# A change to a kernel

A Trainium2 kernel in Tile. Each change is traced through the code before it is run; then its result is given, and at the end why.

## The inputs

From the reference program:

~~~python
D_MODEL = 1024
BATCH = 1
SEQ = 256
DEPTH = 2
CHUNK = 128
EPS = 1e-6
A_GROUPS = 4
A_GROUP_DIM = 128
A_WIDTH = A_GROUPS * A_GROUP_DIM
B_HEADS = 4
B_KEY_DIM = 64
B_VAL_DIM = 128
B_QK_WIDTH = B_HEADS * B_KEY_DIM
B_V_WIDTH = B_HEADS * B_VAL_DIM
B_GATE_RANK = 16
B_GATE_NORMALIZER = 16.0
EVEN_SPLITS = (A_WIDTH, A_WIDTH, B_QK_WIDTH, B_QK_WIDTH, B_GATE_RANK, B_V_WIDTH, B_V_WIDTH)
EVEN_IN = sum(EVEN_SPLITS)
EVEN_MIX_WIDTH = A_WIDTH + B_V_WIDTH
C_HEADS = 16
C_HEAD_DIM = 64
C_WIDTH = C_HEADS * C_HEAD_DIM
ODD_SPLITS = (C_WIDTH, C_WIDTH, C_WIDTH, C_WIDTH, C_HEADS)
ODD_IN = sum(ODD_SPLITS)
D_FF_DENSE = 2816
N_EXPERTS = 8
TOP_K = 2
D_FF_EXPERT = 3584
N_EVEN = (DEPTH + 1) // 2
N_ODD = DEPTH // 2
kernel_name = "hybrid_gmlp_gla_fox_moe_trunk"
_drawn_inputs = setup_inputs
def setup_inputs(seed: int = 0) -> dict:
    key = jax.random.key(seed)
    ks = iter(jax.random.split(key, 32))
    f32 = jnp.float32
    def nrm(shape, scale):
        return jax.random.normal(next(ks), shape, f32) * scale
    def gain(shape):
        return 1.0 + 0.05 * jax.random.normal(next(ks), shape, f32)
    d = D_MODEL
    return {
        "x": jax.random.normal(next(ks), (BATCH, SEQ, d), f32),
        "even_norm_mix": gain((N_EVEN, d)),
        "even_w_in": nrm((N_EVEN, d, EVEN_IN), d ** -0.5),
        "even_gate_up": nrm((N_EVEN, B_GATE_RANK, B_QK_WIDTH), B_GATE_RANK ** -0.5),
        "even_gate_bias": nrm((N_EVEN, B_QK_WIDTH), 0.1),
        "even_w_s": nrm((N_EVEN, A_GROUPS, CHUNK, CHUNK), CHUNK ** -0.5),
        "even_b_s": 1.0 + 0.1 * jax.random.normal(next(ks), (N_EVEN, A_GROUPS, CHUNK), f32),
        "even_ln_g": gain((N_EVEN, A_WIDTH)),
        "even_ln_b": nrm((N_EVEN, A_WIDTH), 0.02),
        "even_head_g": gain((N_EVEN, B_HEADS, B_VAL_DIM)),
        "even_w_o": nrm((N_EVEN, EVEN_MIX_WIDTH, d), EVEN_MIX_WIDTH ** -0.5),
        "even_norm_ffn": gain((N_EVEN, d)),
        "even_ffn_w1": nrm((N_EVEN, d, D_FF_DENSE), d ** -0.5),
        "even_ffn_w3": nrm((N_EVEN, d, D_FF_DENSE), d ** -0.5),
        "even_ffn_w2": nrm((N_EVEN, D_FF_DENSE, d), D_FF_DENSE ** -0.5),
        "odd_norm_mix": gain((N_ODD, d)),
        "odd_w_in": nrm((N_ODD, d, ODD_IN), d ** -0.5),
        "odd_forget_bias": 2.0 + 0.5 * jax.random.normal(next(ks), (N_ODD, C_HEADS), f32),
        "odd_q_g": gain((N_ODD, C_HEAD_DIM)),
        "odd_k_g": gain((N_ODD, C_HEAD_DIM)),
        "odd_w_o": nrm((N_ODD, C_WIDTH, d), C_WIDTH ** -0.5),
        "odd_norm_ffn": gain((N_ODD, d)),
        "odd_router": nrm((N_ODD, d, N_EXPERTS), d ** -0.5),
        "odd_exp_w1": nrm((N_ODD, N_EXPERTS, d, D_FF_EXPERT), d ** -0.5),
        "odd_exp_w3": nrm((N_ODD, N_EXPERTS, d, D_FF_EXPERT), d ** -0.5),
        "odd_exp_w2": nrm((N_ODD, N_EXPERTS, D_FF_EXPERT, d), D_FF_EXPERT ** -0.5),
        "final_norm": gain((d,)),
    }
def setup_inputs(seed=0):
    import zlib
    import numpy as np
    out = dict(_drawn_inputs(seed))
    spreads = {}
    factors = {'even_ln_b': 3.491, 'odd_q_g': 4.599, 'odd_k_g': 4.676}
    for name, (base, spread) in spreads.items():
        noise = np.random.default_rng([zlib.crc32(name.encode()), seed]).standard_normal(out[name].shape)
        drawn = base * np.exp(spread * noise) if base else spread * noise
        out[name] = __import__('jax').numpy.asarray(drawn.astype(out[name].dtype))
    for name, factor in factors.items():
        out[name] = (out[name] * factor).astype(out[name].dtype)
    return out
~~~

## The kernel

This version passes the check below. Parts that the changes do not touch are left out, as marked.

~~~python
import numpy as np
from contextlib import ExitStack
import concourse.bass as bass
import concourse.tile as tile
from concourse import mybir
from concourse.bass import ds
F32 = mybir.dt.float32
F32R = mybir.dt.float32r
BF16 = mybir.dt.bfloat16
U32 = mybir.dt.uint32
I32 = mybir.dt.int32
AF = mybir.ActivationFunctionType
OP = mybir.AluOpType
AX = mybir.AxisListType
D = 1024
EPS = 1e-6
RAW_A, RAW_B, SPB = 5, 9, 4
SP_EVEN, SP_FFN = 1, 1
ND = 4
AT = (7, 12)
NT = ((), (0, 2))
RAW_ORDER = (7, 0, 2, 1, 3, 6, 4, 5, 8)
LEVELS = (64, 32, 16, 8, 4, 2, 1)
C_TRI, C_STRICT, C_ONES, C_IOTA, C_EI, C_N = 0, 128, 256, 384, 512, 520
E_U, E_LM, E_N = 0, 1152, 1152 + 448
def shape_constants():
# ... lines 27 to 34 left out
    for i, m in enumerate(LEVELS):
        b = (t // (2 * m)) * 2 * m + m - 1
        u[i if i < 4 else i + 1] = np.where(t > b, (p > b) & (p <= t), (p > t) & (p <= b))
        s = p
        r = np.arange(64)[None, :]
        tt = (r // m) * 2 * m + m + r % m
# ... lines 41 to 47 left out
def body(tc, A, out):
    nc = tc.nc
    V, S, T, G = nc.vector, nc.scalar, nc.tensor, nc.gpsimd
    ctx = ExitStack()
    with ctx:
        perm = ctx.enter_context(tc.tile_pool(name="perm", bufs=1))
        rawp = ctx.enter_context(tc.tile_pool(name="rawp", bufs=RAW_A))
        sp = ctx.enter_context(tc.tile_pool(name="sp", bufs=SPB))
        sm = ctx.enter_context(tc.tile_pool(name="sm", bufs=2))
        psum = ctx.enter_context(tc.tile_pool(name="psum", bufs=1, space=bass.MemoryType.PSUM))
        def P_mm():
            return psum.tile([128, 512], F32, name="mm", tag="mm", bufs=4)
        def P_tr():
            return psum.tile([128, 512], F32, name="tr", tag="tr", bufs=2)
        def P_y():
            return psum.tile([128, 512], F32, name="y", tag="y", bufs=2)
        big = ctx.enter_context(tc.tile_pool(name="big", bufs=1))
        x = perm.tile([128, 2, D], F32, name="x")
        xsrc = A["x"].rearrange("o (a p) d -> p (o a) d", p=128)
        ident = perm.tile([128, 128], F32, name="ident")
# ... lines 68 to 70 left out
        nhalf = perm.tile([128, 16], F32, name="nhalf")
        G.memset(nhalf, -0.5)
        cst = perm.tile([128, C_N], F32, name="cst")
        rr = perm.tile([128, 8, 8], F32, name="rr")
        small = perm.tile([128, 3], F32, name="small")
# ... lines 76 to 79 left out
        def bcast(ap, n):
            return bass.AP(tensor=ap.tensor, offset=ap.offset, ap=[[0, 128], [1, n]])
        def gain(ap, eng=None):
            g = sm.tile([128, D], F32, name="gain", tag="gain", bufs=1)
            (eng or nc.gpsimd).dma_start(g, bcast(ap, D))
            return g
        gains = []
        class Slot:
            def __init__(self, pool, tag):
                self.pool, self.tag = pool, tag
            def tile(self, shape, dtype, name, tag):
                return self.pool.tile(shape, dtype, name=name, tag=self.tag)
        raws = [rawp] * RAW_A
        count, once = [0], {}
        def raw_tile(k, n):
            src = once.pop(count[0], None)
            if src is None:
                src = raws[count[0] % len(raws)]
                count[0] += 1
            r = src.tile([128, 2048], F32, name="raw", tag="raw")
            return r[:, :k * n].rearrange("p (k n) -> p k n", k=k)
        def load(ap, fine=False):
            k, n = ap.shape[1], ap.shape[2]
            step = min(k, 2048 // n)
            res = []
            for k0 in range(0, k, step):
                r = raw_tile(step, n)
                m = 1 if fine else step
                for j in range(0, step, m):
                    nc.sync.dma_start(r[:, j:j + m], ap[:, k0 + j:k0 + j + m])
                res.append(r)
            return res
        def whole():
            return tuple(sp.tile([128, 1024], F32R, name=n, tag=n) for n in ("wh", "wl"))
        def extra(pool, tag):
            def pair():
                t = pool.tile([128, 2, 1024], F32R, name="w", tag=tag)
                return t[:, 0], t[:, 1]
            return pair
        pairs, turn_of = [], [0]
        def phase(*more):
            pairs[:] = [whole] * SPB + list(more)
            turn_of[0] = 0
        def pair():
            turn_of[0] += 1
            return pairs[(turn_of[0] - 1) % len(pairs)]()
# ... lines 126 to 139 left out
        def mm3(ps, a, w, start, stop):
            T.matmul(ps, a[0], w[0], start=start, stop=False)
            T.matmul(ps, a[0], w[1], start=False, stop=False)
            mm_last[:] = [T.matmul(ps, a[1], w[0], start=False, stop=stop).ins]
        mm_last = []
        def wcols(ap, c0, n):
            return ap[:, c0:c0 + n].rearrange("(k p) n -> p k n", p=128)
        def rstd_of(ss, n, scale):
            m = sm.tile([128, 16], F32, name="m", tag="ms")
            V.tensor_scalar(m[:, :n], ss, scale, EPS, op0=OP.mult, op1=OP.add)
            r = sm.tile([128, 16], F32, name="r", tag="rstd")
            G.tensor_tensor(r[:, :n], m[:, :n], nhalf[:, :n], op=OP.pow)
            return r
        def rstd_log(ss, n, scale):
            m = sm.tile([128, 16], F32, name="m", tag="ms")[:, :n]
            V.tensor_scalar(m, ss, scale, EPS, op0=OP.mult, op1=OP.add)
            r = sm.tile([128, 16], F32, name="r", tag="rstd")
# ... lines 157 to 159 left out
            t = sm.tile([128, 16], F32, name="t", tag="rt")[:, :n]
# ... lines 161 to 164 left out
            return r
        def to_T(src, n, dst_h, dst_l, d0):
            pt = P_tr()
            for j in range(n):
                T.transpose(pt[:, j * 128:(j + 1) * 128], src[:, j * 128:(j + 1) * 128], ident)
            pv = pt[:, :n * 128].rearrange("p (j t) -> p j t", j=n)
            hv, lv = dst_h[:, d0:d0 + n], dst_l[:, d0:d0 + n]
            a = S.activation(hv, pv, AF.Copy)
            return a, V.tensor_sub(lv, pv, hv.bitcast(F32))
        def rms(tt, g, after=None, h=None):
            if h is None:
                h = sm.tile([128, D], F32, name="h", tag="h")
            ss = sm.tile([128, 1], F32, name="ss", tag="ss")
            S.activation(h, x[:, tt], AF.Square, accum_out=ss)
            if after is None:
                r = rstd_of(ss, 1, 1.0 / D)
            else:
                with tc.issue_after(after.ins):
                    r = rstd_of(ss, 1, 1.0 / D)
            for c in range(2):
                cs = slice(c * 512, (c + 1) * 512)
                yield c, h, V.scalar_tensor_tensor(h[:, cs], x[:, tt, cs], r[:, 0:1], g[:, cs],
                                                   op0=OP.mult, op1=OP.mult)
        def norm_T(g):
            hh = perm.tile([128, 8, 256], F32R, name="hTh", tag="hTh")
            hl = perm.tile([128, 8, 256], F32R, name="hTl", tag="hTl")
            after = None
            for tt in range(2):
                ts = slice(tt * 128, (tt + 1) * 128)
                for half, h, after in rms(tt, g, after):
                    if not mm_last:
                        to_T(h[:, half * 512:(half + 1) * 512], 4, hh[:, :, ts], hl[:, :, ts], half * 4)
                yield hh, hl
                if mm_last:
                    with tc.issue_after(mm_last[-1]):
                        for half in range(2):
                            to_T(h[:, half * 512:(half + 1) * 512], 4, hh[:, :, ts], hl[:, :, ts], half * 4)
                yield hh, hl
        def tsl(a, k, tt):
            return (a[0][:, k, tt * 128:(tt + 1) * 128], a[1][:, k, tt * 128:(tt + 1) * 128])
        later = []
        def flush():
            while later:
                later.pop(0)()
        def proj_g(aT, src, sink, n=512, tt_outer=False):
            w = split(load(src))
            K = len(w)
            ps = [P_mm(), P_mm()]
            if tt_outer:
                order = [(k, tt) for tt in range(2) for k in range(K)]
            else:
                order = [(k, tt) for k in range(K) for tt in range(2)]
            for i, (k, tt) in enumerate(order):
                mm3(ps[tt][:, :n], tsl(aT, k, tt), w[k], k == 0, k == K - 1)
                if k == K - 1:
                    sink(tt, ps[tt][:, :n])
                if i == 5:
                    flush()
                yield
        def proj_T_g(aT, rs, sink, nb=4):
            w = split(rs)
            ps = [P_mm() for _ in range(nb)]
            for k in range(8):
                for j in range(nb):
                    wh, wl = (w[k][i][:, j * 128:(j + 1) * 128] for i in range(2))
                    o = ps[j][:, :256]
                    T.matmul(o, wh, aT[0][:, k], start=k == 0, stop=False)
                    T.matmul(o, wh, aT[1][:, k], start=False, stop=False)
                    T.matmul(o, wl, aT[0][:, k], start=False, stop=k == 7)
                    if k == 7:
                        sink(j, o)
                    if j % 2 == 1:
                        yield
        def drain(g):
            for _ in g:
                pass
        def weave(mains, side):
            wait = 0
            for m in mains:
                for _ in m:
                    while side is not None and wait <= 0:
                        wait = next(side, None)
                        if wait is None:
                            side = None
                    wait = (wait or 0) - 1
            if side is not None:
                drain(side)
        def proj(*a, **k):
            drain(proj_g(*a, **k))
        def proj_T(*a, **k):
            drain(proj_T_g(*a, **k))
        def logsig(pool, dst, z, n, bias=0.0):
            p = z.shape[0]
            a = pool.tile([p, n], F32, name="lsa") if hasattr(pool, "tile") else pool[:, 0]
            S.activation(a, z, AF.Abs, bias=bias)
            S.activation(a, a, AF.Exp, scale=-1.0)
            S.activation(a, a, AF.Ln, bias=1.0)
            if isinstance(bias, float):
                V.scalar_tensor_tensor(dst, z, 0.0, a, op0=OP.min, op1=OP.subtract)
            else:
                b = pool[:, 1]
                V.tensor_scalar(b, z, bias, 0.0, op0=OP.add, op1=OP.min)
                V.tensor_sub(dst, b, a)
        def add_x(tt, c0, n, ps):
            V.tensor_add(x[:, tt, c0:c0 + n], x[:, tt, c0:c0 + n], ps)
        def out_proj(mixT, src, norm):
            for c in range(2):
                g = proj_g(mixT, wcols(src, c * 512, 512),
                           lambda tt, ps, c=c: add_x(tt, c * 512, 512, ps), tt_outer=True)
                for i, _ in enumerate(g):
                    if c == 1 and i in AT:
                        next(norm)
            return next(norm, None)
        last_silu = None
        def gated(ps1, ps3, n, pool=None):
            nonlocal last_silu
            s1 = (pool or sm).tile([128, 512], F32, name="s1", tag="s1", bufs=2)[:, :n]
            last_silu = S.activation(s1, ps1, AF.Silu)
            V.tensor_mul(s1, ps3, s1)
            return s1
        def dense_ffn(aT, fp, norm0, norm):
            w1, w3, w2 = (A[f"even_ffn_w{i}"][0] for i in (1, 3, 2))
            F = w1.shape[1]
            fs = [(0, F % 512)] * (F % 512 > 0) + [(f0, 512) for f0 in range(F % 512, F, 512)]
            def turn(s1, n):
                res = []
                for tt in range(2):
                    fh = fp.tile([128, 4, 128], F32R, name="fh", tag="fh", bufs=2)
                    fl = fp.tile([128, 4, 128], F32R, name="fl", tag="fl", bufs=2)
                    to_T(s1[tt], n // 128, fh, fl, 0)
                    res.append((fh, fl))
                return res
            def down(f0, n, fT, norm=None):
                w = split(load(w2[f0:f0 + n].rearrange("(k p) n -> p k n", p=128)))
                K = n // 128
                for tt in range(2):
                    y = [P_y(), P_y()]
                    for k in range(K):
                        for c in range(2):
                            mm3(y[c], (fT[tt][0][:, k], fT[tt][1][:, k]),
                                tuple(q[:, c * 512:(c + 1) * 512] for q in w[k]), k == 0, k == K - 1)
                        if norm is not None and k in NT[tt]:
                            hT = next(norm)
                    for c in range(2):
                        add_x(tt, c * 512, 512, y[c])
                if norm is not None:
                    return next(norm)
            prev = None
            for i, (f0, n) in enumerate(fs):
                p1, p3 = {}, {}
                g1 = proj_g(aT, wcols(w1, f0, n), p1.__setitem__, n, tt_outer=i == 0)
                g3 = proj_g(aT, wcols(w3, f0, n), p3.__setitem__, n, tt_outer=i == 0)
                for _ in range(9 if i else 8):
                    next(g1)
                if i == 0:
                    for _ in range(8):
                        next(g3)
                    next(norm0)
                if prev is not None:
                    fT = turn(prev[0], prev[2])
                drain(g1)
                if prev is not None:
                    down(prev[1], prev[2], fT)
                drain(g3)
                prev = ([gated(p1[tt], p3[tt], n, fp) for tt in range(2)], f0, n)
            return down(prev[1], prev[2], turn(prev[0], prev[2]), norm)
        def even_mixer(mx):
            win = A["even_w_in"][0]
            nc.sync.dma_start(x[:, 0], xsrc[:, 0])
            g = gain(A["even_norm_mix"], nc.sync)
            nc.sync.dma_start(x[:, 1], xsrc[:, 1])
            rg = load(wcols(win, 1536, 128))
            rq = load(wcols(win, 1024, 512))
            gu = mx.tile([17, 256], F32, name="gu")
            nc.sync.dma_start(gu[0:16], A["even_gate_up"][0])
            nc.sync.dma_start(gu[16:17], A["even_gate_bias"])
            cse = mx.tile([128, E_N], F32, name="cse", tag="cse")
            nc.sync.dma_start(cse, A["cse"])
            lng = mx.tile([128, 512], F32, name="lng")
            nc.sync.dma_start(lng, bcast(A["even_ln_g"], 512))
            lnb = mx.tile([128, 512], F32, name="lnb")
            nc.sync.dma_start(lnb, bcast(A["even_ln_b"], 512))
            ws = mx.tile([128, 4, 128], F32, name="ws")
            bs = mx.tile([128, 4, 128], F32, name="bs")
            hg = mx.tile([128, 512], F32, name="hg")
            *_, hT = norm_T(g)
            gains.append(gain(A["even_norm_ffn"]))
            qT = mx.tile([128, 2, 256], F32, name="qT")
            kT = mx.tile([128, 2, 256], F32, name="kT")
            def sink_qk(j, ps):
                if j < 2:
                    S.activation(qT[:, j], ps, AF.Copy, scale=0.125)
                else:
                    S.activation(kT[:, j - 2], ps, AF.Copy)
            glT = mx.tile([32, 256], F32, name="glT")
# ... lines 360 to 364 left out
            lah = mx.tile([128, 2, 256], F32R, name="lah")
            lal = mx.tile([128, 2, 256], F32R, name="lal")
# ... lines 367 to 370 left out
            la = mx.tile([128, 512], F32, name="la")
# ... lines 372 to 374 left out
            um = mx.tile([128, 9, 128], F32R, name="um", tag="um")
            S.activation(um, cse[:, E_U:E_U + 1152].rearrange("p (u t) -> p u t", u=9), AF.Copy)
            lmask = mx.tile([128, 7, 64], I32, name="lmask")
# ... lines 378 to 385 left out
            vb = mx.tile([128, 2, 512], F32, name="vb")
            aT = mx.tile([128, 2, 2, 2, 128], F32, name="aT")
            st = mx.tile([128, 2, 256], F32, name="state")
            sog = mx.tile([128, 2, 512], F32, name="sog")
            vn = mx.tile([128, 2, 512], F32, name="vn")
            po, ro = {}, {}
            def linear_attention():
                E0 = big.tile([128, 4, 2, 2, 128], F32, name="E0", tag="b0")
                E1 = big.tile([128, 3, 2, 2, 128], F32, name="E1", tag="b1")
                KD = mx.tile([128, 2, 128], F32, name="KD")
                CU = mx.tile([128, 2, 128], F32, name="CU")
# ... lines 397 to 432 left out
                kd = mx.tile([128, 256], F32, name="kd")
                V.tensor_copy(kd, pt[:, :256])
                yield 1
                for i, m in enumerate(LEVELS):
                    W = mx.tile([128, 2, 2, 128], F32, name="W", tag="W", bufs=2)
                    def lv(ap):
                        return ap.rearrange("p a (n w m) -> p (a n) w m", w=2, m=m)
# ... lines 440 to 473 left out
                for c in range(2):
# ... lines 475 to 484 left out
                    sq = sm.tile([128, 512], F32, name="sqo", tag="h")
                    S.activation(sq, po[c], AF.Square)
                    ss = sm.tile([128, 4], F32, name="sso", tag="sso")
# ... lines 488 to 490 left out
            def sink_v(tt, ps):
                gv = sm.tile([128, 512], F32, name="gv", tag="s1", bufs=2)
                S.activation(gv, ps, AF.Gelu_apprx_tanh)
                sta = sm.tile([128, 6], F32, name="sta", tag="st")
                V.bn_stats(sta, gv)
                mv = sm.tile([128, 2], F32, name="mv", tag="mv")
                V.bn_aggr(mv, sta)
                r = rstd_of(mv[:, 1:2], 1, 1.0)
                V.tensor_scalar(gv, gv, mv[:, 0:1], r[:, 0:1], op0=OP.subtract, op1=OP.mult)
                V.tensor_mul(gv, gv, lng)
                V.tensor_add(vn[:, tt], gv, lnb)
            def sink_vb(tt, ps):
                S.activation(vb[:, tt], ps, AF.Copy)
                ro[tt, "vb"] = True
            uT = mx.tile([128, 4, 256], F32, name="uT", tag="cse")
            mix = {}
            def spatial():
                mix["h"] = big.tile([128, 8, 256], F32R, name="mTh", tag="b0")
                mix["l"] = big.tile([128, 8, 256], F32R, name="mTl", tag="b1")
                for c in range(2):
# ... lines 511 to 514 left out
                    a = sm.tile([128, 4, 128], F32, name="a", tag="s1", bufs=2)
# ... lines 516 to 521 left out
            def sink_og(tt, ps):
                S.activation(sog[:, tt], ps, AF.Silu)
                V.tensor_mul(sog[:, tt], sog[:, tt], hg)
            def mains():
                yield proj_g(hT, wcols(win, 512, 512), sink_v)
                G.affine_select(ws, ws, pattern=[[0, 4], [1, 128]], base=0, channel_multiplier=-1,
                                compare_op=OP.is_ge, fill=0.0)
                yield proj_g(hT, wcols(win, 1552, 512), sink_vb)
                yield proj_T_g(hT, load(wcols(win, 0, 512)),
                               lambda j, ps: S.activation(uT[:, j], ps, AF.Gelu_apprx_tanh))
                og = proj_g(hT, wcols(win, 2064, 512), sink_og, tt_outer=True)
                for i in range(2):
                    next(og)
                spatial()
                yield og
            weave(mains(), linear_attention())
            for c in range(2):
                ob = sm.tile([128, 512], F32, name="ob", tag="s1", bufs=2)
                for h in range(4):
                    V.scalar_tensor_tensor(ob[:, h * 128:(h + 1) * 128], po[c][:, h * 128:(h + 1) * 128],
                                           ro[c][:, h:h + 1], sog[:, c, h * 128:(h + 1) * 128],
                                           op0=OP.mult, op1=OP.mult)
                to_T(ob, 4, mix["h"][:, :, c * 128:(c + 1) * 128], mix["l"][:, :, c * 128:(c + 1) * 128], 4)
            return lambda norm: out_proj((mix["h"], mix["l"]), A["even_w_o"][0], norm)
        def odd_mixer(hT, norm, mx, slots, dram):
            win = A["odd_w_in"][0]
            fr = raw_tile(8, 128)
            V.memset(fr, 0.0)
            nc.gpsimd.dma_start(fr[:, :, 0:16], wcols(win, 4096, 16))
            gk = mx.tile([128, 1], F32, name="gk")
            V.tensor_scalar(gk, small[:, 0:1], small[:, 1:2], 0.125, op0=OP.mult, op1=OP.mult)
            gains.append(gain(A["odd_norm_ffn"]))
            qT = big.tile([128, 8, 256], F32, name="fqT", tag="b0")
            kT = big.tile([128, 8, 256], F32, name="fkT", tag="b1")
            def sink_qk(dst, scale, c):
                def f(tt, ps):
                    sq = sm.tile([128, 512], F32, name="sqh", tag="h")
                    S.activation(sq, ps, AF.Square)
                    ss = sm.tile([128, 8], F32, name="ssh", tag="sso")
                    V.tensor_reduce(ss, sq.rearrange("p (h d) -> p h d", h=8), axis=AX.X, op=OP.add)
                    r = rstd_log(ss, 8, 1.0 / 64)
                    n = sm.tile([128, 512], F32, name="qn", tag="s1", bufs=2)
                    V.tensor_mul(n.rearrange("p (h d) -> p h d", h=8),
                                 ps.rearrange("p (h d) -> p h d", h=8),
                                 r[:, 0:8, None].to_broadcast([128, 8, 64]))
                    def turn():
                        pt = P_tr()
                        for j in range(4):
                            T.transpose(pt[:, j * 128:(j + 1) * 128], n[:, j * 128:(j + 1) * 128], ident)
                        pv = pt.rearrange("p (j t) -> p j t", j=4)
                        dv = dst[:, c * 4:(c + 1) * 4, tt * 128:(tt + 1) * 128]
                        if scale is None:
                            S.activation(dv, pv, AF.Copy)
                        else:
                            V.tensor_scalar(dv, pv, scale, None, op0=OP.mult)
                    later.append(turn)
                return f
            g = proj_g(hT, wcols(win, 0, 512), sink_qk(qT, None, 0), tt_outer=True)
            for _ in range(8):
                next(g)
            next(norm)
            drain(g)
            tmp = slots[7].tile([128, 2048], F32, name="tmp", tag="raw")
            lsp = tmp[0:16, 0:1024].rearrange("p (a t) -> p a t", a=4)
            lfT, cT = lsp[:, 0], lsp[:, 1]
            lf, cn = (tmp[:, 1024 + 32 * i:1056 + 32 * i].rearrange("p (a h) -> p a h", a=2) for i in range(2))
            proj_T(hT, [fr], lambda j, ps: logsig(lsp[:, 2:4], lfT, ps[0:16], 256, small[0:16, 2:3]), nb=1)
            pt = P_tr()
            for tt in range(2):
# ... lines 591 to 593 left out
            pc = P_y()
            T.matmul(pc[:, 0:16], tri, lf[:, 0], start=True, stop=True)
            T.matmul(pc[:, 16:32], ones, lf[:, 0], start=True, stop=False)
            T.matmul(pc[:, 16:32], tri, lf[:, 1], start=False, stop=True)
            pd = P_y()
            T.matmul(pd[0:16, 0:128], lf[:, 0], tri, start=True, stop=True)
            T.matmul(pd[0:16, 128:256], lf[:, 0], ones, start=True, stop=False)
            T.matmul(pd[0:16, 128:256], lf[:, 1], tri, start=False, stop=True)
            V.tensor_copy(cn.rearrange("p a h -> p (a h)"), pc[:, 0:32])
            V.tensor_copy(cT, pd[0:16, 0:256])
            cd = dram.tile([16, 256], F32, name="cd")
            nc.gpsimd.dma_start(cd, cT)
            CB1 = [slots[i].tile([128, 8, 256], F32, name="CB1", tag="raw") for i in range(2)]
            CB0 = slots[2].tile([128, 2, 8, 128], F32, name="CB0", tag="raw")
# ... lines 608 to 616 left out
            v = slots[3].tile([128, 2, D], F32, name="v", tag="raw")
            def sink_vv(c):
                return lambda tt, ps: S.activation(v[:, tt, c * 512:(c + 1) * 512], ps, AF.Copy)
            proj(hT, wcols(win, 2048, 512), sink_vv(0))
            rs = mx.tile([128, 2, 16], F32, name="rs", tag="sel")
            oall = slots[4].tile([128, 2, D], F32, name="oall", tag="raw")
            lp = slots[6].tile([128, 4, 512], F32, name="lp", tag="raw")
            turns = [0, 0]
            def scores(tt, hs):
# ... lines 626 to 634 left out
                mx_ = sm.tile([128, 4], F32, name="mx", tag="mx")
# ... lines 636 to 639 left out
                nm = sm.tile([128, 4], F32, name="nm", tag="nm")
# ... lines 641 to 645 left out
            def turn_p(lg):
                pt = P_tr()
                for j in range(4):
                    T.transpose(pt[:, j * 128:(j + 1) * 128], lg[:, j * 128:(j + 1) * 128], ident)
                pT = lp[:, 2 + turns[1] % 2]
                turns[1] += 1
                V.tensor_copy(pT, pt)
                return pT
            def values(tt, hs, pT, po):
                for j, h in enumerate(hs):
                    for sb in range(tt + 1):
                        T.matmul(po[:, (h % 8) * 64:(h % 8 + 1) * 64],
                                 pT[:, (j * (tt + 1) + sb) * 128:(j * (tt + 1) + sb + 1) * 128],
                                 v[:, sb, h * 64:(h + 1) * 64], start=sb == 0, stop=sb == tt)
            pos_ = {}
            def attention(tt, hb, h0):
# ... lines 662 to 678 left out
                if h0 + 2 * nh == hb * 8 + 8:
                    ri = sm.tile([128, 8], F32, name="ri", tag="ri")
# ... lines 681 to 687 left out
            og = slots[5].tile([128, 2, D], F32, name="og", tag="raw")
            def sink_og(c):
                return lambda tt, ps: V.tensor_copy(og[:, tt, c * 512:(c + 1) * 512], ps)
            def finish(tt):
                S.activation(og[:, tt], og[:, tt], AF.Sigmoid)
                for c in range(2):
                    o = og[:, tt, c * 512:(c + 1) * 512]
                    V.tensor_mul(o, oall[:, tt, c * 512:(c + 1) * 512], o)
                    to_T(o, 4, mh[:, :, tt * 128:(tt + 1) * 128], ml[:, :, tt * 128:(tt + 1) * 128], 4 * c)
            weave([proj_g(hT, wcols(win, 3072, 512), sink_og(0))], attention(0, 1, 8))
            last = proj_g(hT, wcols(win, 3584, 512), sink_og(1), tt_outer=True)
            def head():
                for _ in range(8):
                    next(last)
                    yield
            weave([head()], attention(1, 1, 8))
            weave([last], attention(1, 1, 12))
            mh = big.tile([128, 8, 256], F32R, name="fmh", tag="b0")
            ml = big.tile([128, 8, 256], F32R, name="fml", tag="b1")
            for tt in range(2):
                finish(tt)
            return lambda: out_proj((mh, ml), A["odd_w_o"][0], iter([None] * 3))
        def moe(mp):
            ew1, ew3, ew2 = (A[f"odd_exp_w{i}"][0] for i in (1, 3, 2))
            FC = ew1.shape[2] // 512
            def w_of(e, f):
                return (wcols(ew1[e], f * 512, 512), wcols(ew3[e], f * 512, 512),
                        ew2[e, f * 512:(f + 1) * 512].rearrange("(k p) n -> p k n", p=128))
            cb = cst[:, C_TRI:C_TRI + 128].bitcast(BF16)
            V.tensor_copy(cb, cst[:, C_STRICT:C_STRICT + 256])
            rw = sm.tile([128, 8, 16], F32R, name="rw", tag="s1", bufs=2)
            S.activation(rw[:, :, 0:8], rr, AF.Copy)
            V.tensor_sub(rw[:, :, 8:16], rr, rw[:, :, 0:8].bitcast(F32))
            hn = [sm.tile([128, D], F32, name="hn", tag="h") for _ in range(2)]
            iota_e = cst[:, C_EI:C_EI + 8]
            lg = mp.tile([128, 2, 8], F32, name="lgt")
            v8 = mp.tile([128, 2, 8], F32, name="v8")
            i8 = mp.tile([128, 2, 8], U32, name="i8")
            f8 = mp.tile([128, 2, 2], F32, name="f8")
            oh = mp.tile([128, 2, 8], F32, name="oh")
            mask = mp.tile([128, 2, 8], F32, name="mask")
            maskb = mp.tile([128, 2, 8], BF16, name="maskb")
            pos = mp.tile([128, 2, 8], F32, name="pos")
# ... lines 731 to 735 left out
            def q(op, /, *a, **k):
                with ExitStack() as st:
                    for i in queue.values():
                        st.enter_context(tc.issue_after(i))
                    r = op(*a, **k)
                queue[r.ins.engine] = r.ins
                return r
            hT = (perm.tile([128, 8, 256], F32R, name="hTh", tag="hTh"),
                  perm.tile([128, 8, 256], F32R, name="hTl", tag="hTl"))
            ss = mp.tile([128, 2, 2], F32, name="ss2")
            rs = mp.tile([128, 2], F32, name="rs2")
            pt, pl = {}, {}
            w1 = []
            def half(c):
                return slice(c * 512, (c + 1) * 512)
            def square(tt, c):
                q(S.activation, hn[tt][:, half(c)], x[:, tt, half(c)], AF.Square,
                  accum_out=ss[:, tt, c:c + 1])
            def rstd(tt):
                q(V.tensor_tensor, rs[:, tt:tt + 1], ss[:, tt, 0:1], ss[:, tt, 1:2], op=OP.add)
                q(V.tensor_scalar, rs[:, tt:tt + 1], rs[:, tt:tt + 1], 1.0 / D, EPS,
                  op0=OP.mult, op1=OP.add)
                q(G.tensor_tensor, rs[:, tt:tt + 1], rs[:, tt:tt + 1], nhalf[:, 0:1], op=OP.pow)
            def scale(tt, c):
                q(V.scalar_tensor_tensor, hn[tt][:, half(c)], x[:, tt, half(c)], rs[:, tt:tt + 1],
                  gains[2][:, half(c)], op0=OP.mult, op1=OP.mult)
            def turn_h(tt, c):
                pt[tt, c] = P_tr()
                for j in range(4):
                    q(T.transpose, pt[tt, c][:, j * 128:(j + 1) * 128],
                      hn[tt][:, (c * 4 + j) * 128:(c * 4 + j + 1) * 128], ident)
            def hi_h(tt, c):
                q(S.activation, hT[0][:, c * 4:c * 4 + 4, tt * 128:(tt + 1) * 128],
                  pt[tt, c].rearrange("p (j t) -> p j t", j=4), AF.Copy)
            def lo_h(tt, c):
                ts = slice(tt * 128, (tt + 1) * 128)
                q(V.tensor_sub, hT[1][:, c * 4:c * 4 + 4, ts],
                  pt[tt, c].rearrange("p (j t) -> p j t", j=4),
                  hT[0][:, c * 4:c * 4 + 4, ts].bitcast(F32))
            def hi_w(i):
                wh = sp.tile([128, 1024], F32R, name="wh", tag="wh").rearrange("p (k n) -> p k n", k=2)
                wl = sp.tile([128, 1024], F32R, name="wl", tag="wl").rearrange("p (k n) -> p k n", k=2)
                q(S.activation, wh, l1[i // 2][:, (i % 2) * 2:(i % 2) * 2 + 2], AF.Copy)
                w1.append((wh, wl))
            def lo_w(i):
                for j in range(2):
                    q(V.tensor_sub, w1[i][1][:, j], l1[i // 2][:, (i % 2) * 2 + j], w1[i][0][:, j].bitcast(F32))
            def route(tt, c):
                if c == 0:
                    pl[tt] = P_mm()[:, 0:16]
                for k in range(4 * c, 4 * c + 4):
                    a = tsl(hT, k, tt)
                    q(T.matmul, pl[tt], a[0], rw[:, k], start=k == 0, stop=False)
                    q(T.matmul, pl[tt], a[1], rw[:, k], start=False, stop=k == 7)
            def top(tt):
                yield q(V.tensor_reduce, lg[:, tt], pl[tt].rearrange("p (a e) -> p e a", a=2),
                        axis=AX.X, op=OP.add)
                yield q(V.max, v8[:, tt], lg[:, tt])
                yield q(V.max_index, i8[:, tt], v8[:, tt], lg[:, tt])
                yield q(V.tensor_copy, f8[:, tt], i8[:, tt, 0:2])
                yield q(V.tensor_scalar, oh[:, tt], iota_e, f8[:, tt, 0:1], None, op0=OP.is_equal)
                yield q(V.scalar_tensor_tensor, maskb[:, tt], iota_e, f8[:, tt, 1:2], oh[:, tt],
                        op0=OP.is_equal, op1=OP.add)
            def place(tt):
                if tt:
                    q(T.matmul, pp[1][:, 0:8], cb[:, 128:256], maskb[:, 0], start=True, stop=False)
                q(T.matmul, pp[tt][:, 0:8], cb[:, 0:128], maskb[:, tt], start=tt == 0, stop=True)
            def select(tt):
                yield q(V.scalar_tensor_tensor, mask[:, tt], iota_e, f8[:, tt, 1:2], oh[:, tt],
                        op0=OP.is_equal, op1=OP.add)
                yield q(V.scalar_tensor_tensor, pos[:, tt], pp[tt][:, 0:8], 1.0, mask[:, tt],
                        op0=OP.add, op1=OP.mult)
                yield q(V.tensor_scalar, sel0[:, tt], iota, pos[:, tt, 0:1], None, op0=OP.is_equal)
            def collect(c):
                pt["x", c] = P_tr()
                for j in range(4):
                    k = c * 4 + j
                    for tt in range(2):
                        q(T.matmul, pt["x", c][:, j * 128:(j + 1) * 128],
                          hn[tt][:, k * 128:(k + 1) * 128], sel0[:, tt].bitcast(F32),
                          start=tt == 0, stop=tt == 1)
            def dense(tt, i):
                if i == 0:
                    pl["d", tt] = P_mm()
                for k in range(ND):
                    a, w = tsl(hT, k, tt), [v[:, k % 2] for v in w1[k // 2]]
                    q(T.matmul, pl["d", tt], a[i == 1], w[i == 2], start=i + k == 0,
                      stop=i == 2 and k == ND - 1)
            def hi_d(tt):
                q(S.activation, fs[:, tt], pl["d", tt], AF.Copy)
            def hi_x(c):
                q(S.activation, xb[0][:, c * 4:c * 4 + 4, 0:128],
                  pt["x", c].rearrange("p (j t) -> p j t", j=4), AF.Copy)
            def lo_x(c):
                q(V.tensor_sub, xb[1][:, c * 4:c * 4 + 4, 0:128],
                  pt["x", c].rearrange("p (j t) -> p j t", j=4),
                  xb[0][:, c * 4:c * 4 + 4, 0:128].bitcast(F32))
            ex = mp.tile([128, 2], F32, name="ex")
            def odds():
                q(V.tensor_sub, ex, v8[:, :, 1], v8[:, :, 0])
                q(S.activation, ex, ex, AF.Exp)
            sel0 = mp.tile([128, 2, 128], F32R, name="sel", tag="sel")
# ... lines 838 to 853 left out
            fs = big.tile([128, 2, 512], F32, name="fs", tag="b0")
# ... lines 855 to 862 left out
            xb = (perm.tile([128, 8, 256], F32R, name="xbh", tag="hTh"),
                  perm.tile([128, 8, 256], F32R, name="xbl", tag="hTl"))
# ... lines 865 to 868 left out
            def gates():
                w1 = mp.tile([128, 2], F32, name="w1")
# ... lines 871 to 873 left out
                gt = mp.tile([128, 2, 8], F32, name="gt")
# ... lines 875 to 884 left out
                cmax = mp.tile([128, 1], F32, name="cmax")
                q(V.tensor_reduce, cmax, pc, axis=AX.X, op=OP.max)
                q(V.tensor_copy, cint, cmax)
            gs = mp.tile([128, 2, 8, 2], F32R, name="gs")
            cint = mp.tile([128, 1], I32, name="cint")
            hp, xps = [], []
            def part(tt):
                if tt:
                    hi = sm.tile([128, D], F32R, name="hi", tag="h")
                    lo = mp.tile([128, D], F32R, name="lo")
                else:
                    t = mp.tile([128, 2, D], F32R, name="hl", tag="hl")
                    hi, lo = t[:, 0], t[:, 1]
                q(S.activation, hi, hn[tt], AF.Copy)
                q(V.tensor_sub, lo, hn[tt], hi.bitcast(F32))
                hp.append((hi, lo))
            def side_of(par):
                return [b[:, :, par * 128:(par + 1) * 128] for b in xb]
            def gather(posms, iota, par):
                n = len(posms)
                sel = mp.tile([128, 2, 256], F32R, name="sel", tag="sel")
# ... lines 906 to 911 left out
                if n == 2 and not xps:
                    xps.append(sm.tile([128, 8, 128], F32, name="xp", tag="h"))
# ... lines 914 to 930 left out
            def second(sels, xp, par):
                xh, xl = side_of(par)
                for c in range(2):
                    ks = slice(c * 4, c * 4 + 4)
                    q(S.activation, xh[:, ks], xp[:, ks], AF.Copy)
                    q(V.tensor_sub, xl[:, ks], xp[:, ks], xh[:, ks].bitcast(F32))
                    yield xh, xl, sels[1:], None
            def back(sel, gate, res):
# ... lines 939 to 944 left out
                sT = mp.tile([128, 256], F32R, name="sT", tag="sT", bufs=2)
                q(S.activation, sT, pb[:, 0:256], AF.Copy)
                gv = mp.tile([128, 1], F32, name="gv1", tag="gv1", bufs=2)
# ... lines 948 to 950 left out
            def scatter(y, sT, gv):
                yb = big.tile([128, 2, D], F32R, name="yb", tag="b0")
# ... lines 953 to 966 left out
            def experts(es, w_of, posm, gate, iota, first=False):
# ... lines 968 to 977 left out
                def ahead():
                    while state["split"] < min(len(seq), state["mm"] + SPB):
# ... lines 980 to 986 left out
                        wh = sp.tile([128, 1024], F32R, name="wh", tag="wh").rearrange("p (k n) -> p k n", k=m)
                        wl = sp.tile([128, 1024], F32R, name="wl", tag="wl").rearrange("p (k n) -> p k n", k=m)
# ... lines 989 to 1019 left out
                for i in range(n + 1):
                    def downs(st, fT):
                        nonlocal y, side
                        f = steps[st][1]
                        if f == 0:
                            y = [P_y(), P_y()]
                        for j in range(4):
                            quarter("B", st, j, y, fT, f == 0 and j == 0, f == FC - 1 and j == 3)
                            yield j
                            ahead()
                        if f == FC - 1 and st < n - 1:
                            side = scatter(y, *prev[1][0])
# ... lines 1032 to 1056 left out
                    s1 = sm.tile([128, 512], F32, name="s1", tag="s1", bufs=2)
# ... lines 1058 to 1095 left out
            def turn(s1, dst=None):
                if dst is None:
                    t = sm.tile([128, 2, 4, 128], F32R, name="fT", tag="gain", bufs=1)
                    dst = t[:, 0], t[:, 1]
                pf = P_tr()
                for j in range(4):
                    q(T.transpose, pf[:, j * 128:(j + 1) * 128], s1[:, j * 128:(j + 1) * 128], ident)
                pv = pf.rearrange("p (j t) -> p j t", j=4)
                q(S.activation, dst[0], pv, AF.Copy)
                q(V.tensor_sub, dst[1], pv, dst[0].bitcast(F32))
                return dst
            def close(y, sT, gv):
# ... lines 1108 to 1110 left out
                yb = big.tile([128, 2, D], F32R, name="yb", tag="b0")
# ... lines 1112 to 1121 left out
                def plus(tt, c):
                    q(V.tensor_add, x[:, tt, half(c)], x[:, tt, half(c)], ps[tt, c])
                    q(S.activation, hf[:, tt, half(c)], x[:, tt, half(c)], AF.Square,
                      accum_out=ss[:, tt, c:c + 1])
                def put(tt, c):
                    q(V.scalar_tensor_tensor, hf[:, tt, half(c)], x[:, tt, half(c)], rs[:, tt:tt + 1],
                      g[:, half(c)], op0=OP.mult, op1=OP.mult)
                    nc.sync.dma_start(osrc[:, tt, half(c)], hf[:, tt, half(c)])
# ... lines 1130 to 1133 left out
            with tc.If(over > 128):
                iota2 = cst[:, C_ONES:C_ONES + 128]
                V.tensor_scalar(iota2, iota, 128.0, None, op0=OP.add)
                with tc.For_i(0, 8, 1) as ei:
                    queue.clear()
                    pe = mp.tile([128, 2, 1], F32, name="pe")
                    V.tensor_scalar(pe, pos[:, :, ds(ei, 1)], 1.0, None, op0=OP.mult)
                    ge = mp.tile([128, 2, 2], F32R, name="ge")
                    V.tensor_scalar(ge, gs[:, :, ds(ei, 1)].rearrange("p a e n -> p a (e n)").bitcast(F32),
                                    1.0, None, op0=OP.mult)
                    def w_dyn(e, f):
                        a1, a3 = (w[ds(ei, 1), :, f * 512:(f + 1) * 512].rearrange(
                            "e (k p) n -> p (e k) n", p=128) for w in (ew1, ew3))
                        return a1, a3, ew2[ds(ei, 1), f * 512:(f + 1) * 512].rearrange(
                            "e (k p) n -> p (e k) n", p=128)
# ... lines 1149 to 1151 left out
        def final():
            g = raw_tile(1, D)[:, 0]
            nc.sync.dma_start(g, bcast(A["final_norm"], D))
            hf = raw_tile(2, D)
            after = None
            for tt in range(2):
                for c, h, after in rms(tt, g, after, hf[:, tt]):
                    cs = slice(c * 512, (c + 1) * 512)
                    nc.sync.dma_start(osrc[:, tt, cs], h[:, cs])
        with tc.tile_pool(name="mx", bufs=1) as mx:
            phase(*[extra(mx, f"w{i}") for i in range(SP_EVEN)])
            out_even = even_mixer(mx)
        with tc.tile_pool(name="fp", bufs=1) as fp:
            phase(*[extra(fp, f"w{i}") for i in range(SP_FFN)])
            norm0 = norm_T(gains[0])
            hT = out_even(norm0)
            gains.append(gain(A["odd_norm_mix"]))
            norm1 = norm_T(gains[1])
            hT = dense_ffn(hT, fp, norm0, norm1)
        with tc.tile_pool(name="mp", bufs=1) as mp, tc.tile_pool(name="rawq", bufs=1) as rawq, \
                tc.tile_pool(name="dram", bufs=1, space=bass.MemoryType.DRAM) as dram:
            slots = [Slot(rawq, f"r{i}") for i in range(RAW_B)]
            phase(extra(rawq, "r8"))
            with tc.issue_after(last_silu.ins):
                pre = S.preload_act_table_set("natural_log_exp_and_others")
            with tc.issue_after(pre.ins):
                odd_mixer(hT, norm1, mp, slots, dram)()
            raws[:] = [slots[i] for i in RAW_ORDER[:3]] + [rawp] * 3 + [slots[i] for i in RAW_ORDER[3:6]] + \
                [rawp] * 2 + [slots[i] for i in RAW_ORDER[6:]] + [Slot(big, "b1")]
            count[0] = 0
            once[5] = Slot(mp, "hl")
            moe(mp)
def kernel(**inputs):
    import concourse.bacc as _bacc
    from concourse.bass_utils import run_bass_kernel_spmd as _run
    nc = _bacc.Bacc("TRN2", target_bir_lowering=False, num_devices=1,
                     dynamic_dma_scratch_size=2048)
    arrays, aps = {}, {}
# ... lines 1190 to 1194 left out
    small[:, 0] = np.tile(inputs["odd_q_g"][0], 2)
    small[:, 1] = np.tile(inputs["odd_k_g"][0], 2)
# ... lines 1197 to 1199 left out
    for n, a in arrays.items():
        aps[n] = nc.dram_tensor(n, a.shape, F32, kind="ExternalInput").ap()
# ... lines 1202 to 1204 left out
    o = nc.dram_tensor("out", (1, 256, 1024), F32, kind="ExternalOutput").ap()
# ... lines 1206 to 1210 left out
~~~

## The check

Each version is built for the chip and then run in the instruction-level simulator with its race detector on. The run must end, and the outputs must be finite and agree with the reference within bounds. A version can fail by a data race, a semaphore race, a deadlock, NaN or inf, wrong values, a read of memory that it has not written, or a refusal by the build. The simulator fills memory that was never written with NaN and refuses most reads of bytes that still belong to an earlier tile. Tile gives a tile its slot at its first write; tiles of one tag take their slots in the order in which the code first writes them, while other ready work may be reordered; a deadlock over slots is found when the kernel is built.

## Change 1, to the kernel above

~~~diff
--- before.py
+++ after.py
@@ -17,8 +17,8 @@
 RAW_A, RAW_B, SPB = 5, 9, 4
 SP_EVEN, SP_FFN = 1, 1
 ND = 4
-AT = (7, 12)
-NT = ((), (0, 2))
+AT = (7, 13)
+NT = ((), (0, 0))
 RAW_ORDER = (7, 0, 2, 1, 3, 6, 4, 5, 8)
 LEVELS = (64, 32, 16, 8, 4, 2, 1)
 C_TRI, C_STRICT, C_ONES, C_IOTA, C_EI, C_N = 0, 128, 256, 384, 512, 520
~~~

### Trace

1. Hunk by hunk.
   - `AT = (7, 13)`: moves the second `next(norm)` inside `out_proj` from step 12 to step 13. It drives `norm0`, so it touches the `hTh`/`hTl` tiles, the `h` tag and the `tr` PSUM tag.
   - `NT = ((), (0, 0))`: alters at which `k` the last `down` of `dense_ffn` calls `next(norm)`. It drives `norm1`, with the same tags. No shape or pool changes.

2. What one advance of `norm_T` does, when `mm_last` is non-empty. The generator has two `yield hh, hl` per `tt`.
   - Advance 1: the `rms` of `tt=0`, which fills `h`.
   - Advance 2: `to_T` of `tt=0` into `hh[:, :, 0:128]` and `hl[:, :, 0:128]`.
   - Advance 3: `rms` of `tt=1`.
   - Advance 4: `to_T` of `tt=1` into columns 128:256.
   - `mm_last` is filled by every `mm3`, so both `norm0` and `norm1` take this branch. Only the very first norm, drained in `even_mixer` by `*_, hT = norm_T(g)`, transposes inside the `rms` loop.

3. First hunk: does step 13 exist, and is the count still four?
   - `wcols(src, c * 512, 512)` of a 1024-row weight gives 8 k-blocks. With `tt_outer=True` the order has 16 steps, i = 0..15; `split` is left out, but `K = len(w)` being 8 follows from the passing use of hT's 8 blocks.
   - At c=1, i=7 is (k=7, tt=0). `sink` runs `add_x` before that `yield`, so `x[:, 0]` is complete when advance 1 squares it.
   - i=13 is (k=5, tt=1). Advance 2 transposes `tt=0`, queued behind the latest `mm_last[-1]`.
   - After i=15 has added into `x[:, 1]`, `return next(norm, None)` is advance 3.
   - `dense_ffn` makes advance 4 with `next(norm0)`, after 8 steps of `g1` and 8 of `g3`. At i == 0 these are tt-outer, so they read only `tt=0` columns.
   - Four advances, each half written before it is read. This hunk closes by the count.

4. Second hunk: how many times does the last `down` advance `norm1`?
   - F = 2816, F % 512 = 256, so `fs` is (0,256), (256,512), ..., (2304,512). The last entry has n=512, K=4.
   - The test is `if norm is not None and k in NT[tt]`. For tt=0 the tuple is empty, so nothing runs.
   - For tt=1 the old tuple (0, 2) matches at k=0 and k=2: two advances.
   - The new tuple (0, 0) is only a membership test. k=0 matches once; k=1, 2, 3 do not match. One advance.
   - `return next(norm)` then follows the `add_x` of `tt=1`. So `down` makes two advances where it made three.

5. What has been written when `dense_ffn` returns?
   - Advance 1 at k=0 did `rms` of `tt=0`, whose `add_x` calls had been issued. The `return` is now advance 2, the transpose of `tt=0`.
   - The returned pair `hT` is the right tile pair, with columns 0:128 written and 128:256 not.

6. Does `odd_mixer` make up the missing advance?
   - It runs `g = proj_g(hT, wcols(win, 0, 512), ..., tt_outer=True)`, eight steps (k=0..7, tt=0). They read columns 0:128, which are written.
   - `next(norm)` follows. It used to be advance 4; it is now advance 3, `rms` of `tt=1` into `h`, without `to_T`.
   - `drain(g)` then issues step 8, (k=0, tt=1): `mm3(ps[1], tsl(aT, 0, 1), ...)`. `tsl` takes `a[0][:, 0, 128:256]` and `a[1][:, 0, 128:256]`.
   - Nothing else in the printed code calls `next(norm)`. `odd_mixer` ends with `out_proj(..., iter([None] * 3))`, a different iterator, and `norm1` is passed nowhere else. Advance 4 never happens.

7. What do those bytes hold?
   - `hTh` and `hTl` come from `perm` with `bufs=1`, so the new tile takes the slot that `norm0`'s tile used. Columns 128:256 still carry that earlier tile's data, never written under the new tile.
   - The stated simulator refuses such a read. The absent write cannot be supplied by reordering, since no instruction for it exists.
   - No deadlock arises first: the first write of the new pair still follows the earlier tile's readers, all issued before the final `down`.

8. Weighing. The first hunk is a harmless move by one step. The second drops one generator advance, so the tt=1 half of the odd layer's transposed input is never produced, and the first tt=1 matmul of the odd q projection meets it on every schedule. Wrong values would only be the consequence if stale bytes were let through. The forecast is a refused read of another tile's bytes.

Verdict before the run: it reads memory that it has not written, or goes out of bounds (chance of passing: 2 in 100).

### Result

The version read memory that it had not written, or went out of bounds.

~~~text
RuntimeError: Attempt to read data for sbuf tensor hTh_2498 (id: 349) accessed memory that's potentially conflicting with
  - hTh_1074 (line 189, 
~~~

## Trying a fix

Steps 4 to 7 found this fault: `NT = ((), (0, 0))` drops one advance of `norm1`. The refused `hTh_2498` is likely its tile, whose columns 128:256 stay unwritten, and `hTh_1074`, from line 189 in `norm_T`, likely the earlier tile; the message is cut there. The repair needs two distinct k values.

~~~diff
--- before.py
+++ after.py
@@ -19,5 +19,5 @@
 ND = 4
 AT = (7, 13)
-NT = ((), (0, 0))
+NT = ((), (0, 1))
 RAW_ORDER = (7, 0, 2, 1, 3, 6, 4, 5, 8)
 LEVELS = (64, 32, 16, 8, 4, 2, 1)
~~~

With (0, 1) the last `down` advances `norm1` at k=0 and k=1 and once more at its return, so the advance in `odd_mixer` is again the fourth and writes columns 128:256 before the tt=1 matmuls read them. The second advance keeps the change's earlier place, one k sooner than before. `AT = (7, 13)` stays. The remaining risk is an order of instructions or slots not met before, which looks small. Chance of passing: 93 in 100.

The patched version passed the check.

The run confirms the restored fourth advance; the patched version was not run on a chip. The patch cures the fault and keeps `AT = (7, 13)`; the second advance of `norm1` in the last `down` falls at k=1, sooner than the original k=2 but not at the k=0 that the change named. "keeps the change's earlier place" is false: under `(0, 0)` the second advance fell at the `return`. "needs two distinct k values" is too strong: a second `next(norm)` beside the one in `odd_mixer` would also supply the advance. `AT = (7, 13)` was never tested alone.

## Why change 1 failed

The rule comes from the code: `norm_T` fills its tiles over four advances once `mm_last` is non-empty, and the tt=1 half is written only in the fourth. Before the change, `(0, 2)` gave the final `down` two matches, so with its `return` and the advance in `odd_mixer` the count reached four.

A chip would be harmed (not run): every projection that `odd_mixer` makes from `hT` for the second 128 tokens would use stale bytes, likely the normalised FFN input that `norm0` left there.

The trace in hindsight. The forecast of a refused read was right. Step 4 decided it, by reading the duplicate in `(0, 0)` as one match; steps 5 and 6 carried the count to the first tt=1 read. Recounted: six entries in `fs`, the last of 512 columns with K=4; i=13 is k=5 of tt=1; `norm0` gets four advances, `norm1` three, and four again in the patched version, whose pass bears the count out. Step 3's K of 8 agrees with `load` but rests on the unprinted `split`; step 7's naming of `norm0`'s tile as the previous owner is likely, not shown in full.

To carry over. When a change edits the places at which a generator is advanced, find for each part of its output the advance that writes it, and count that at least so many advances come before that part's first reader. Here the tt=0 half needs two and the tt=1 half four. A repeated entry in a tuple used with `in` counts once, so the last write can vanish.
